# A change to a kernel

A Trainium2 kernel in Tile. Each change is traced through the code before it is run; then its result is given, and at the end why.

## The inputs

From the reference program:

~~~python
D_MODEL = 1024
BATCH = 1
SEQ = 256
DEPTH = 2
GRID_W = 64
CTX_LEN = 256
HG_HEADS = 8
HG_DK = 128
HG_DV = 128
HG_WIDTH = HG_HEADS * HG_DK
HG_CHUNK = 32
AT_HEADS = 8
AT_KV_HEADS = 2
AT_HEAD_DIM = 128
AT_GROUP = AT_HEADS // AT_KV_HEADS
AT_WIDTH = AT_HEADS * AT_HEAD_DIM
AT_KV_WIDTH = AT_KV_HEADS * AT_HEAD_DIM
AT_BLOCK = 128
ROPE_THETA = 10000.0
MB_INNER = 2 * D_MODEL
MB_HEAD_DIM = 64
MB_HEADS = MB_INNER // MB_HEAD_DIM
MB_STATE = 128
MB_GROUPS = 4
MB_HEADS_PER_GROUP = MB_HEADS // MB_GROUPS
MB_CONV = 5
MB_CHUNK = 128
MB_BC_WIDTH = MB_GROUPS * MB_STATE
MB_CONV_DIM = MB_INNER + 2 * MB_BC_WIDTH
FFN_HIDDEN = ((8 * D_MODEL + 3 * 256 - 1) // (3 * 256)) * 256
IN_SIZES = (HG_WIDTH,) * 5 + (AT_WIDTH, AT_KV_WIDTH, AT_KV_WIDTH) + (MB_INNER, MB_CONV_DIM, 2 * MB_HEADS) + (3 * D_MODEL,)
IN_WIDTH = sum(IN_SIZES)
IN_SPLITS = tuple(int(s) for s in np.cumsum(IN_SIZES)[:-1])
DN_ALPHA = (2 * DEPTH) ** 0.25
DN_BETA = (8 * DEPTH) ** -0.25
~~~

The reference program's inputs, by name, type and shape:

~~~text
x: float32 [1, 256, 1024]
c: float32 [1, 1024]
ctx: float32 [1, 256, 1024]
c_ctx: float32 [1024]
w_mod: float32 [2, 1024, 6144]
b_mod: float32 [2, 6144]
w_in: float32 [2, 1024, 14912]
hg_lb: float32 [2, 2, 1024]
hg_gnorm: float32 [2, 128]
at_qnorm: float32 [2, 128]
at_knorm: float32 [2, 128]
mb_conv_w: float32 [2, 5, 3072]
mb_conv_b: float32 [2, 3072]
mb_dt_bias: float32 [2, 2, 32]
mb_a_log: float32 [2, 2, 32]
mb_d: float32 [2, 32]
mb_norm: float32 [2, 2048]
w_br_hg: float32 [2, 1024, 1024]
w_br_at: float32 [2, 1024, 1024]
w_br_mb: float32 [2, 2048, 1024]
w_out: float32 [2, 1024, 1024]
ln1_g: float32 [2, 1024]
ln1_b: float32 [2, 1024]
w_ffn_in: float32 [2, 1024, 5632]
w_ffn_out: float32 [2, 2816, 1024]
ln2_g: float32 [2, 1024]
ln2_b: float32 [2, 1024]
~~~

## The kernel

This version passes the check below. Parts that the changes do not touch are left out, as marked.

~~~python
import math
from contextlib import ExitStack
import concourse.bass as bass
import concourse.tile as tile
from concourse import mybir
F32 = mybir.dt.float32
F32R = mybir.dt.float32r
I32 = mybir.dt.int32
AF = mybir.ActivationFunctionType
ALU = mybir.AluOpType
AX = mybir.AxisListType.X
P = 128
DM = 1024
ND = 8
# ... lines 15 to 19 left out
T = SEQ + CTX
ALPHA = (2 * DEPTH) ** 0.25
FFN = 2816
# ... lines 23 to 28 left out
O_MZ, O_MX, O_DT, O_GT = 6656, 8704, 11776, 11840
O_MB, O_MC = O_MX + 2048, O_MX + 2560
# ... lines 31 to 34 left out
def vw(ap, off, dims):
    return bass.AP(ap.tensor, ap.offset + off, [list(ap.ap[0])] + [list(d) for d in dims])
# ... lines 37 to 47 left out
    live = [a, b]
# ... lines 49 to 56 left out
class Weave:
    def __init__(self):
        self.side, self.n = iter(()), 0
    def __call__(self, main, side, nm, ns, lead=0, lag=0):
        side, n, j = chain(self.side, side), self.n + ns, 0
        for i, _ in enumerate(main):
# ... lines 63 to 69 left out
class Weights:
    def __init__(self, net, raw, hl, ahead, split_ahead):
        self.net, self.nc = net, net.nc
        self.raw, self.hl = raw, hl
# ... lines 74 to 77 left out
    def add(self, key, parts, split=True):
        self.specs.append((key, parts, split))
    def _load(self, i):
        parts = self.specs[i][1]
        t = self.raw.tile([P, 1024], F32, tag="raw", name="wraw")
# ... lines 83 to 90 left out
    def _split(self, i):
# ... lines 92 to 94 left out
        hi = self.hl.tile([P, 1024], F32R, tag="wh", name="wh")
        lo = self.hl.tile([P, 1024], F32R, tag="wl", name="wl")
# ... lines 97 to 99 left out
    def take(self, key):
        i = self.pos
        assert self.specs[i][0] == key, (self.specs[i][0], key)
        self.pos += 1
        while self.loaded < min(len(self.specs), i + 1 + self.ahead):
            self._load(self.loaded)
            self.loaded += 1
        while self.splitted < min(len(self.specs), i + 1 + self.split_ahead):
            self._split(self.splitted)
            self.splitted += 1
        if self.specs[i][2]:
            return self.st.pop(i)
        return self.rt.pop(i)[1]
class Net:
    def __init__(self, tc, io, ctx, dbg=None):
        self.tc, self.nc, self.io = tc, tc.nc, io
# ... lines 116 to 119 left out
        self.wraw = pool("wraw", bufs=4)
        self.whl = pool("whl", bufs=3)
        self.wp = pool("wp", bufs=1)
        self.dp = pool("dp", bufs=1, space=bass.MemoryType.DRAM)
        self.psg = pool("psg", bufs=3, space=bass.MemoryType.PSUM)
# ... lines 125 to 130 left out
    def a(self, dt=F32, name="a"):
        return self.wp.tile([P, 512], dt, tag="a", name=name, bufs=self.n_a)
# ... lines 133 to 141 left out
    def pg(self):
        return self.psg.tile([P, 512], F32, tag="g", name="g")
    def ps(self, name="s"):
        return self.pss.tile([P, 512], F32, tag="s", name=name)
    def act(self, out, in_, f, **k):
        return self.nc.scalar.activation(out, in_, f, **k)
    def tt(self, out, a, b, op):
        return self.nc.vector.tensor_tensor(out=out, in0=a, in1=b, op=op)
# ... lines 150 to 161 left out
        if self.dbgs is not None and name in self.dbgs:
# ... lines 163 to 174 left out
    def setup(self):
        nc, io, cp = self.nc, self.io, self.cp
        c = self.s(16)
        nc.sync.dma_start(out=c, in_=io["cc"])
# ... lines 179 to 192 left out
        for l in range(DEPTH):
            v = cp.tile([P, NV], F32, name=f"vec{l}")
            nc.gpsimd.dma_start(out=v, in_=io["pack"][l])
# ... lines 196 to 201 left out
        nc.gpsimd.dma_start(out=self.ident, in_=io["k_ident"])
        self.neg = cp.tile([P, 2, P], F32, name="neg")
        nc.gpsimd.dma_start(out=self.neg, in_=io["k_neg"])
        self.hmask = cp.tile([P, 6, 32], F32, name="hmask")
        nc.gpsimd.dma_start(out=self.hmask, in_=io["k_hmask"])
    def par(self, l, o, n=1):
        return self.vec[l][:, o:o + n]
    def lower_bounds(self):
        h = self.s(32)
        self.nc.gpsimd.dma_start(out=h, in_=self.io["lb"])
# ... lines 212 to 214 left out
    def mod_spec(self, l, j, c):
        w = self.io["w_mod"][l][256 * c:256 * c + 256, 512 * j:512 * j + 512]
        self.w.add(("mod", l, j, c), [w.rearrange("(k p) c -> p k c", p=P)], False)
    def mod_step(self, l, j, c):
        if c == 0:
            self.mps = self.ps("mod")
        raw = self.w.take(("mod", l, j, c))
# ... lines 222 to 233 left out
        return self.lay[l]["mod"][:, 8 * i:8 * i + 8, :]
    def plan_tick(self):
        if self.tick_plan < len(self.ticks):
            self.mod_spec(*self.ticks[self.tick_plan])
            self.tick_plan += 1
    def tick(self):
        if self.tick_run < self.tick_plan:
            self.mod_step(*self.ticks[self.tick_run])
            self.tick_run += 1
    HALF = ((0, 256, 1), (256, 512, 0))
    def many(self, n, dt=F32, name="m"):
        return [self.a(dt, name) for _ in range(n)]
    def load_x(self, d0, d1):
        for d in range(d0, d1):
            t = self.a(name="xin")
            self.nc.scalar.dma_start(out=t, in_=self.io["xt"][:, d, :])
            self.xa[d] = t
    def new_h(self):
        self.hh, self.hl = self.many(ND, F32R, "hh"), self.many(ND, F32R, "hl")
    def modulate_first(self, d0, d1):
        sc = self.s(16)[:, 0:2 * (d1 - d0)].rearrange("p (d v) -> p d v", v=2)
        self.ts(sc, self.mod(0, 1)[:, d0:d1], 1.0, ALU.add)
        for d in range(d0, d1):
            h = self.a(name="h")
            for t0, t1, v in self.HALF:
                self.ts(h[:, t0:t1], self.xa[d][:, t0:t1], sc[:, d - d0, v:v + 1], ALU.mult,
                        self.mod(0, 0)[:, d, v:v + 1], ALU.add)
            self.split(self.hh[d], self.hl[d], h)
    def spill_x(self, q0):
        self.xd = self.dp.tile([P, ND, T], F32, name="xd")
        for d in range(ND):
            self.nc.gpsimd.dma_start(out=self.xd[:, d, q0:T], in_=self.xa[d][:, q0:T])
    def reload_x(self, l, q0):
        self.xa = self.many(ND, name="xa")
        for d in range(ND):
            x = self.xa[d][:, q0:T]
            self.nc.gpsimd.dma_start(out=x, in_=(self.xd if l else self.io["xt"])[:, d, q0:T])
            if l == 0:
                self.act(x, x, AF.Copy, scale=ALPHA)
    def mm3(self, out, xh, xl, yh, yl, first, last):
        self.mm(out, xh, yh, first, False)
        self.mm(out, xh, yl, False, False)
# ... lines 276 to 295 stand in the diff
        t = self.b_raw(F32, "rawp")
        for m in range(2):
            for j in self.raw_parts(ln):
                ps = self.pg()
                for k in range(ND):
                    a, b = (z[:, k % 4, P * m:P * m + P] for z in w[k // 4])
                    o = RAW * j
                    self.mm3(ps[:, 0:RAW], a, b, ln["raw"][k][:, o:o + RAW], ln["raw"][k][:, 2 * RAW + o:3 * RAW + o],
                             k == 0, k == ND - 1)
                o = RAW * (2 * m + j)
                e = out[m][j] = t[:, o:o + RAW]
                self.act(e, ps[:, 0:RAW], AF.Copy)
        self.tick()
        return out
    def raw_parts(self, ln):
        return (0, 1) if ln["q0"] == 0 else (1,)
    def raw_end(self, ln, e, j):
        mul, add = ln["rows"]
        z = e[:, 0:256]
        o = 256 * j - ln["q0"]
        self.tt(z, z, mul[:, o:o + 256], ALU.mult)
        self.stt(z, add[:, o:o + 256], e[:, 256:257], z, ALU.mult, ALU.add)
        return z, e[:, 257:258]
    def raw_split(self, ln):
        if ln["ga"] is None:
            return
        for d in range(len(ln["raw"]), len(ln["r"]) if len(ln["r"]) >= self.PIVOT else 0):
            z = self.b_raw()
            ln["raw"].append(z)
            g2 = self.modf[:, 0]
            for j in self.raw_parts(ln):
                x = ln["r"][d][:, 256 * j:256 * j + 256]
                hi, lo = (z[:, o:o + 256] for o in (RAW * j, 2 * RAW + RAW * j))
                g = g2[:, 2 * d + 1 - j:2 * d + 2 - j]
                self.act(hi, x, AF.Copy, scale=g)
                self.stt(lo, x, g, hi, ALU.mult, ALU.subtract)
            gh, gl = ln["gb"]
            self.act(vw(z, 256, [[RAW, 2], [1, 2]]), gh[:, 4 * d:4 * d + 4].rearrange("p (j i) -> p j i", i=2), AF.Copy)
            self.nc.vector.tensor_copy(vw(z, 2 * RAW + 256, [[RAW, 2], [1, 2]]),
                                       gl[:, 4 * d:4 * d + 4].rearrange("p (j i) -> p j i", i=2))
    def unit_t(self, key, js):
        out = {j: self.pg() for j in js}
        for h in range(0, ND, 4):
            wh, wl = self.w.take((key, h))
            for j in js:
                for tt in (0, 1):
                    t0 = 256 * j + P * tt
                    for k in range(h, h + 4):
                        self.mm3(out[j][:, 256 * tt:256 * tt + 256], self.hh[k][:, t0:t0 + P], self.hl[k][:, t0:t0 + P],
                                 wh[:, k - h], wl[:, k - h], tt + k == 0, tt + k == ND)
        self.tick()
        return out
    def acc(self, out, pairs):
        n = len(pairs)
        for i, (l, r) in enumerate(pairs):
            self.mm(out, l, r, i == 0, i == n - 1)
    def hgrn_plan(self, l, p):
        w = self.io["w_in"][l]
        for n, o in (("hi", O_HI), ("hq", O_HQ), ("hff", O_HFF), ("hfb", O_HFB), ("hg", O_HG)):
            self.plan_w((n, l, p), w, [(o + 256 * p, 256)])
    def hgrn_in(self, l, p, wc, st):
# ... lines 357 to 359 left out
        ps = self.unit_t(("hi", l, p), (0, 1))
# ... lines 361 to 365 left out
        ps = self.unit_f(("hq", l, p), [(q0, T)] * 2)
# ... lines 367 to 374 left out
        for dr, n in enumerate(("hff", "hfb")):
            ps = self.unit_f((n, l, p), [(0, T)] * 2)
# ... lines 377 to 386 left out
        ps = self.unit_t(("hg", l, p), (0, 1) if wc else (1,))
# ... lines 388 to 393 left out
    def hgrn_head(self, l, st, m, wc, oh, ol):
# ... lines 395 to 399 left out
        tiles = range(b0 // P, 4)
# ... lines 401 to 420 left out
        def blocks(dst, o, rhs, kk):
            for j, tt in enumerate(tiles):
# ... lines 423 to 432 left out
        ps = self.ps("small")
# ... lines 434 to 450 left out
        for h in (32, 64):
            for j, tt in enumerate(tiles):
# ... lines 453 to 465 left out
        ps = self.ps("far")
        for j, tt in enumerate(tiles):
            s, t, i = P * tt, P * (tt ^ 1), tt % 2
            self.mm(ps[:, P * j:P * j + P], K[:, T * i + s:T * i + s + P], Q[:, T * (1 - i) + t:T * (1 - i) + t + P])
        grow(128)
        off = self.a(name="off")
        self.act(off[:, 0:P * ntl], ps[:, 0:P * ntl], AF.Copy)
        yield
        ps = self.ps("cross")
        for s in range(2):
            for dr in range(2):
                self.mm(ps[:, SEQ * s:SEQ * s + SEQ], K[:, T * dr + P * s:T * dr + P * s + P],
                        Q[:, T * (1 - dr) + CTX:T * (1 - dr) + T], dr == 0, dr == 1)
        crs = self.a(name="crs")
        self.act(crs, ps, AF.Copy)
        yield
        po = self.ps("o")
        for j, tt in enumerate(tiles):
            pr = [(att[:, P * j:P * j + P], v[tt]), (off[:, P * (j ^ 1):P * (j ^ 1) + P], v[tt ^ 1])]
            if tt >= 2:
                pr += [(crs[:, SEQ * s + P * (tt - 2):SEQ * s + P * (tt - 2) + P], v[s]) for s in range(2)]
            self.acc(po[:, P * j:P * j + P], pr)
        yield
        sq = self.a(name="sq")
        n = P * ntl
        self.act(sq[:, 0:n], po[:, 0:n], AF.Square)
        r = self.s(4)[:, 0:ntl]
        self.nc.vector.tensor_reduce(out=r, in_=vw(sq, 0, [[P, ntl], [1, P]]), op=ALU.add, axis=AX)
        self.ts(r, r, 1.0 / P, ALU.mult, RMS_EPS, ALU.add)
        self.rsqrt(r, ntl)
        og = sq
        for j, tt in enumerate(tiles):
            g = st["g"][tt // 2][:, 256 * (tt % 2) + P * m:256 * (tt % 2) + P * m + P]
            self.stt(og[:, P * j:P * j + P], po[:, P * j:P * j + P], r[:, j:j + 1], g, ALU.mult, ALU.mult)
        ps = self.ps("oT")
        for j in range(ntl):
            self.tr(ps[:, P * j:P * j + P], og[:, P * j:P * j + P])
        gn = self.par(l, V_GN)
        self.act(oh[:, b0:T], ps[:, 0:n], AF.Copy, scale=gn)
        self.stt(ol[:, b0:T], ps[:, 0:n], gn, oh[:, b0:T], ALU.mult, ALU.subtract)
        yield
    def ssd_dt_plan(self, l):
        self.w.add(("dt", l), [self.io["w_in"][l][:, O_DT:O_DT + 64].rearrange("(k p) c -> p k c", p=P)])
    def ssd_dt(self, l):
        nc, lay = self.nc, self.lay[l]
        R, N = 64, SEQ
        wh, wl = self.w.take(("dt", l))
        ps = self.pg()
        for k in range(ND):
            self.mm3(ps[0:R, :], wh[:, k], wl[:, k], self.hh[k], self.hl[k], k == 0, k == ND - 1)
        self.act(lay["a"], self.par(l, V_AL), AF.Exp)
        self.ts(lay["a"], lay["a"], -1.0, ALU.mult)
        x, m, y, r, z, p = (self.a(name=n)[:, 0:N] for n in ("dx", "dm", "dy", "dr", "dz", "dp"))
        for sg in range(2):
            self.ts(x[R * sg:R * sg + R], ps[0:R, N * sg:N * sg + N], self.par(l, V_DTB)[0:R], ALU.add)
        self.ts(m, x, 0.0, ALU.max)
        self.act(y, x, AF.Abs)
        self.act(y, y, AF.Exp, scale=-1.0)
        self.ts(r, y, 2.0, ALU.add)
        nc.vector.reciprocal(out=r, in_=r)
        self.tt(z, y, r, ALU.mult)
        self.tt(z, z, z, ALU.mult)
        self.ts(p, z, 1.0 / 15.0, ALU.mult)
        for c in (13, 11, 9, 7, 5, 3):
            self.stt(p, p, 1.0 / c, z, ALU.add, ALU.mult)
        self.ts(r, r, 2.0, ALU.mult)
        self.stt(r, p, 1.0, r, ALU.add, ALU.mult)
        dt = z
        self.tt(dt, y, r, ALU.mult)
        self.tt(dt, dt, m, ALU.add)
        self.act(y, m, AF.Exp, scale=-1.0)
        self.tt(y, y, r, ALU.mult)
        self.tt(y, y, m, ALU.add)
        self.act(y, y, AF.Ln)
        ln = r
        self.stt(ln, x, 0.0, y, ALU.min, ALU.add)
        da, one, s = p, m, x
        self.ts(da, dt, lay["a"], ALU.mult)
        nc.vector.memset(one, 1.0)
        for sg in range(2):
            f, b = slice(R * sg, R * sg + 32), slice(R * sg + 32, R * sg + R)
            nc.vector.tensor_tensor_scan(out=s[f], data0=one[f], data1=da[f], initial=0.0, op0=ALU.mult, op1=ALU.add)
            rv = lambda t: vw(t[b], N - 1, [[-1, N]])
            nc.vector.tensor_tensor_scan(out=rv(s), data0=one[b], data1=rv(da), initial=0.0, op0=ALU.mult, op1=ALU.add)
        sd = self.dp.tile([R, T + SEQ], F32, name=f"sd{l}")
        for sg in range(2):
            nc.gpsimd.dma_start(out=sd[:, N * sg:N * sg + N], in_=s[R * sg:R * sg + R])
        es = one
        self.act(es[R:P], s[R:P], AF.Exp)
        nc.gpsimd.dma_start(out=sd[:, T:T + SEQ], in_=es[R:P])
        pt = y
        self.tt(pt, ln, s, ALU.subtract)
        we = z
        self.ts(we[0:32], pt[0:32], s[0:32, N - 1:N], ALU.add)
        self.ts(we[32:R], pt[32:R], s[32:R, 0:1], ALU.add)
        self.last = self.act(we[0:R], we[0:R], AF.Exp)
        ps = self.ps("dtT")
        for j in range(2):
            self.tr(ps[:, P * j:P * j + P], pt[:, P * j:P * j + P])
            self.tr(ps[:, N + R * j:N + R * j + R], we[0:R, P * j:P * j + P])
        tk = self.cp.tile([P, 6, R], F32, tag="tk", name="tk")
        nc.vector.tensor_copy(vw(tk, 0, [[R, 2], [2 * R, 2], [1, R]]), vw(ps, 0, [[P, 2], [R, 2], [1, R]]))
        nc.vector.tensor_copy(vw(tk, 4 * R, [[1, 2 * R]]), ps[:, N:N + 2 * R])
        return sd, tk
    def ssd_plan_x(self, l, g):
# ... lines 571 to 581 stand in the diff
    def evac(self, ps, t0):
        r = self.a(name="craw")
        self.act(r[:, t0:T], ps[:, 0:T - t0], AF.Copy)
        return r
    def conv(self, l, r, n, t0):
        ns = (T - t0) // 256
        u = self.a(name="u")
        cw = vw(self.vec[l], V_CW, [[24, 5], [1, 24]])
        self.act(u[:, t0:T], r[:, t0:T], AF.Identity, scale=cw[:, 2, n:n + 1], bias=self.vec[l][:, V_CB + n:V_CB + n + 1])
        for j in (0, 1, 3, 4):
            d = j - 2
            w = [[256, ns], [1, 256 - abs(d)]]
            o = vw(u, t0 + max(0, -d), w)
            self.stt(o, vw(r, t0 + max(0, d), w), cw[:, j, n:n + 1], o, ALU.mult, ALU.add)
        return u
    def ssd_in(self, l, g, wc, st, early=None):
        q0 = 0 if wc else CTX
        st["x"] = []
        if early:
            ln, raws, more = early
            ps = self.unit_f(("bc", l, g), [(0, T), (q0, T)])
            bc = [self.evac(ps[0], 0), self.evac(ps[1], q0)]
            run(more)
            rs = [self.many(2, name="craw") for _ in range(2)]
            for i in range(2):
                for m, j, e in self.tiles(raws[i]):
                    z, bias = self.raw_end(ln, e, j)
                    self.act(rs[i][m][:, 256 * j:256 * j + 256], z, AF.Identity, bias=bias)
            for i in range(2):
# ... lines 611 to 617 stand in the diff
            bc = None
        st["B"] = self.conv(l, bc[0] if bc else self.evac(ps[0], 0), 16 + g, 0)
        st["C"] = self.conv(l, bc[1] if bc else self.evac(ps[1], q0), 20 + g, q0)
        st["raw"] = [u[:, t0:T] for u, t0 in [(x, 0) for x in st["x"]] + [(st["B"], 0), (st["C"], q0)]]
        yield
    def silus(self, tiles):
        for u in tiles:
            with self.tc.issue_after(self.last.ins):
                self.last = self.act(u, u, AF.Silu)
        yield
    def ssd_z(self, l, g, wc, zs):
        q0 = 0 if wc else CTX
        for i in range(2):
            ps = self.unit_f(("mz", l, g, i), [(q0, T)] * 2)
            for m in range(2):
                z = self.a(name="z")
                self.act(z[:, q0:T], ps[m][:, 0:T - q0], AF.Copy)
                zs.append(z)
            yield
    def ssd_scan(self, l, g, st, dts, wc, ys):
        nc, lay = self.nc, self.lay[l]
        sd, tk = dts
        ts = T + SEQ
        q0 = 0 if wc else CTX
        segs = (0, 1) if wc else (1,)
        s0, ns = segs[0], len(segs)
        xt, bt = [self.b(name="xt") for _ in range(2)], self.a(name="bt")
        xs = lambda tt, o, n: xt[tt // 2][:, 512 * (tt % 2) + o:512 * (tt % 2) + o + n]
        for tt in range(4):
            ps = self.ps("xtok")
            for i in range(4):
                self.tr(ps[:, P * i:P * i + P], st["x"][i][:, P * tt:P * tt + P])
            self.act(xs(tt, 0, 512), ps, AF.Copy)
            yield
        ps = self.ps("Btok")
        for tt in range(4):
            self.tr(ps[:, P * tt:P * tt + P], st["B"][:, P * tt:P * tt + P])
        self.act(bt, ps, AF.Copy)
        yield
        cb = self.b(name="cb")
        for sg in segs:
            ps = self.ps("cb")
# ... lines 660 to 759 left out
        p2 = self.ps("csum3")
        for j in range(nt):
            self.mm(p2[:, 2 * j:2 * j + 2], c[:, P * j:P * j + P], self.cmb[:, 0:2])
        r = self.s(4)[:, 0:nt]
        self.ts(r, vw(p2, 0, [[2, nt]]), scale * DM, ALU.mult, eps, ALU.add)
        self.rsqrt(r, nt)
        return self.spread(r, nt)
    def attn_plan(self, l, names):
        for n, i in names:
            o = {"ak": O_AK, "av": O_AV, "aq": O_AQ}[n] + 256 * i
            self.plan_w((n, l, i), self.io["w_in"][l], [(o, 256)])
    def rms_tok(self, ps, scale):
        sq = self.a(name="sq")
        self.act(sq, ps, AF.Square)
        r = self.s(4)
        self.nc.vector.tensor_reduce(out=r, in_=vw(sq, 0, [[P, 4], [1, P]]), op=ALU.add, axis=AX)
        self.ts(r, r, 1.0 / (P * scale * scale), ALU.mult, RMS_EPS / (scale * scale), ALU.add)
        self.rsqrt(r, 4)
        return r
    def rotate(self, l, key, src, dst, lat):
        lay = self.lay[l]
        if not lat:
            self.tt(vw(dst, 0, [[P, 4], [1, P]]), vw(src, 0, [[P, 4], [1, P]]), vw(lay[key + "n"], 0, [[0, 4], [1, P]]), ALU.mult)
            return
        t = self.a(name="rot")
        tab = lay[key + "r"]
        for j in range(2):
            o = 256 * j
            self.tt(vw(dst, o, [[P, 2], [1, P]]), vw(src, o, [[P, 2], [1, P]]), vw(tab, P * j, [[0, 2], [1, P]]), ALU.mult)
            self.tt(vw(t, o, [[P, 2], [2, 64], [1, 2]]), vw(src, o + 1, [[P, 2], [2, 64], [-1, 2]]),
                    vw(tab, 256 + P * j, [[0, 2], [2, 64], [1, 2]]), ALU.mult)
        self.tt(dst, dst, t, ALU.add)
    def attn_tables(self, l):
        nc, io, e = self.nc, self.io, self.lay[l]
        rp, gn, tb = self.a(name="ropes"), self.a(name="qkn"), self.b(name="rtab")
        nc.gpsimd.dma_start(out=rp, in_=io["k_rope"].rearrange("p a b c -> p (a b c)"))
        for i, (key, name) in enumerate((("q", "at_qnorm"), ("k", "at_knorm"))):
            w = e[key + "n"] = gn[:, P * i:P * i + P]
            nc.gpsimd.dma_start(out=w, in_=io[name][l:l + 1, :].to_broadcast([P, P]))
            r = e[key + "r"] = tb[:, 512 * i:512 * i + 512]
            self.tt(vw(r, 0, [[P, 2], [1, P]]), vw(rp, 0, [[P, 2], [1, P]]), vw(w, 0, [[0, 2], [1, P]]), ALU.mult)
            for j in range(2):
# ... lines 802 to 817 stand in the diff
            for tt in range(4):
                o = 256 * (tt % 2) + P * h
                self.tr(pt[:, P * tt:P * tt + P], rows[tt // 2][:, o:o + P])
            self.act(self.kT[h], pt, AF.Copy)
        yield
        ps = self.unit_t(("av", l, 0), (0, 1))
        vt = self.b(name="vt")
        self.vt = [vt[:, 0:512], vt[:, 512:1024]]
        for j in range(2):
            self.act(self.vt[j], ps[j], AF.Copy)
        yield
    def attn_q(self, l, i, wc, st):
        ps = self.unit_t(("aq", l, i), (0, 1) if wc else (1,))
        qr = self.b(name="qr")
        qs, rs = [qr[:, 0:512], qr[:, 512:1024]], [None, None]
        for j in ps:
            rs[j] = self.rms_tok(ps[j], QSCALE)
            self.rotate(l, "q", ps[j], qs[j], j == 1)
        st[i] = (qs, rs)
        yield
    def attn_head(self, l, h, q, wc, oh, ol):
        nc = self.nc
        qs, rs = q
        kh = h // 4
        b0 = 0 if wc else CTX
        kT = self.kT[kh]
        v = [self.vt[s // 2][:, 256 * (s % 2) + P * kh:256 * (s % 2) + P * kh + P] for s in range(4)]
        qT = self.a(name="qT")
        ps = self.ps("qT")
        for tt in range(b0 // P, 4):
            o = 256 * (tt % 2) + P * (h % 2)
            self.tr(ps[:, P * tt:P * tt + P], qs[tt // 2][:, o:o + P])
        self.act(qT[:, b0:T], ps[:, b0:T], AF.Copy)
        yield
        def soft(ps, o, n, tt, p):
            r = rs[tt // 2][:, 2 * (tt % 2) + h % 2:2 * (tt % 2) + h % 2 + 1]
            m = self.s(3)
            nc.vector.tensor_reduce(out=m[:, 0:1], in_=ps[:, o:o + n], op=ALU.max, axis=AX)
            self.stt(m[:, 1:2], m[:, 0:1], -1.0, r, ALU.mult, ALU.mult)
            self.act(p[:, o:o + n], ps[:, o:o + n], AF.Exp, scale=r, bias=m[:, 1:2], accum_out=m[:, 2:3])
            nc.vector.reciprocal(out=m[:, 2:3], in_=m[:, 2:3])
            self.ts(p[:, o:o + n], p[:, o:o + n], m[:, 2:3], ALU.mult)
# ... lines 860 to 876 left out
        for tt in (2, 3):
# ... lines 878 to 898 left out
    def partial_plan(self, key, w, r0, kt):
        for c in range(4):
            self.plan_w(key + (c,), w[P * r0:P * (r0 + kt), :], [(256 * c, 256)], kt)
    def partial(self, key, o, dst, first, q0):
        for c in range(4):
            if callable(o):
                o = o()
            if not dst:
                dst += self.many(ND, name="acc")
            kt = len(o[0])
            ps = self.unit_f(key + (c,), [(q0, T)] * 2, o, kt)
# ... lines 910 to 917 left out
    def gates_plan(self, l, br, cs=range(4)):
        for c in cs:
            self.plan_w(("gt", l, br, c), self.io["w_in"][l], [(O_GT + DM * br + 256 * c, 256)])
    def dram(self, name):
        return self.dp.tile([P, ND, T], F32, name=name)
    def gate_first(self, l, acc, q0):
        n = T - q0
        self.yd = self.dram(f"ym{l}")
        for c in range(4):
            ps = self.unit_f(("gt", l, 2, c), [(q0, T)] * 2)
# ... lines 928 to 935 left out
    def gates(self, l, br, q0, cs=range(4), f=AF.Sigmoid):
        n = T - q0
        for c in cs:
            ps = self.unit_f(("gt", l, br, c), [(q0, T)] * 2)
# ... lines 940 to 957 left out
    def branch_plan(self, key, w):
        for c in range(4):
            self.plan_w(key + (c,), w, [(256 * c, 256)])
    def branch(self, l, br, key, o, q0, out=None):
# ... lines 962 to 965 left out
        for c in range(4):
# ... lines 967 to 972 left out
            ps = self.unit_f(key + (c,), [(q0, T)] * 2, o)
# ... lines 974 to 983 left out
    def resid(self, l, i, src, d, r, x, q0):
        for t0, t1, v in self.HALF:
            if t0 >= q0:
                self.stt(r[:, t0:t1], src[:, t0 - q0:t1 - q0], self.mod(l, i)[:, d, v:v + 1],
                         x[:, t0:t1], ALU.mult, ALU.add)
    def out_plan(self, l):
        for c in range(4):
            self.plan_w(("wo", l, c), self.io["w_out"][l], [(256 * c, 256)])
    def out_proj(self, l, y, q0):
        ln = self.ln_begin(q0, self.xa, (l, V_L1G, V_L1B, (l, 3)))
        for c in range(4):
            ps = self.unit_f(("wo", l, c), [(q0, T)] * 2, y)
# ... lines 996 to 1006 left out
    def ln_add(self, ln, r):
# ... lines 1008 to 1012 left out
        if len(rs) == np:
            pv = self.a(name="pivot")[:, 0:n]
            self.act(pv, self.colmean([t[:, q0:T] for t in rs * (4 // np)], n), AF.Copy, scale=ND / 4.0)
# ... lines 1016 to 1026 left out
    def ln_stats(self, ln):
# ... lines 1028 to 1033 left out
        for i, c in enumerate((c1, c2)):
# ... lines 1035 to 1049 left out
    def spread(self, x, nt):
# ... lines 1051 to 1054 left out
        ps = self.ps("spread")
        for i, z in enumerate((hi, lo)):
# ... lines 1057 to 1060 left out
    def gains(self, ln, l, ig, ib, nxt):
        v = self.vec[l]
        g, b = v[:, ig:ig + ND], v[:, ib:ib + ND]
# ... lines 1064 to 1074 left out
        hl = ln["gb"] = [self.cp.tile([P, 32], F32R, tag=n, name=n) for n in ("gbh", "gbl")]
        for i, z in enumerate((g2, b2)):
            self.nc.vector.tensor_copy(vw(gb, i, [[4, 8], [2, 2]]), vw(z, 1, [[2, 8], [-1, 2]]))
        self.split(*hl, gb)
    def post_norm(self, ln, raws):
        q0, r = ln["q0"], ln["r"]
        g2, b2 = self.modf[:, 0], self.modf[:, 1]
        mul, add = self.ln_end(ln)
        out = [self.unit_raw(key, ln) for key in raws]
        self.new_h()
        for d in range(ND):
# ... lines 1086 to 1089 left out
            for t0, t1, vv in self.HALF:
                if t0 >= q0:
                    j = 2 * d + vv
                    self.act(h[:, t0:t1], r[d][:, t0:t1], AF.Identity, scale=g2[:, j:j + 1], bias=b2[:, j:j + 1])
            self.split(self.hh[d][:, q0:T], self.hl[d][:, q0:T], h[:, q0:T])
        return out
    def new_x(self, ln, q0):
        for d in range(ND):
# ... lines 1098 to 1103 left out
    def ffn_plan(self, l):
        def group(gi):
            f0, n = self.GROUPS[gi]
            for i in range(n // 2):
                for o in (0, FFN):
                    self.plan_w(("fi", l, gi, i, o), self.io["w_ffn_in"][l], [(o + P * (f0 + 2 * i), 256)])
        group(0)
        for gi in range(len(self.GROUPS)):
            if gi + 1 < len(self.GROUPS):
                group(gi + 1)
            self.partial_plan(("fo", l, gi), self.io["w_ffn_out"][l], *self.GROUPS[gi])
    def ffn(self, l, q0, ln):
# ... lines 1116 to 1119 left out
        def group(gi):
            f0, nt = self.GROUPS[gi]
            oh, ol = self.many(nt, F32R, "oh"), self.many(nt, F32R, "ol")
            for i in range(nt // 2):
                gs = self.many(2, name="fg")
                key = ("fi", l, gi, i, 0)
                if key in raws:
                    for m, j, e in self.tiles(raws[key]):
# ... lines 1128 to 1130 left out
                else:
                    ps = self.unit_f(key, [(q0, T)] * 2)
                    for m in range(2):
                        self.act(gs[m][:, 0:n], ps[m][:, 0:n], AF.Silu)
                key = ("fi", l, gi, i, FFN)
                if key in raws:
                    for m, j, e in self.tiles(raws[key]):
# ... lines 1138 to 1140 left out
                else:
                    ps = self.unit_f(key, [(q0, T)] * 2)
# ... lines 1143 to 1145 left out
                    self.split(oh[2 * i + m][:, q0:T], ol[2 * i + m][:, q0:T], gs[m][:, 0:n])
            return oh, ol
        cur = group(0)
        ng = len(self.GROUPS)
        acc = self.many(ND, name="facc")
        for gi in range(ng):
            nxt = group(gi + 1) if gi + 1 < ng else None
            if gi == 0:
                self.new_x(norm, q0)
            if gi + 1 < ng:
                run(self.partial(("fo", l, gi), cur, acc, gi == 0, q0))
                cur = nxt
        if l + 1 == DEPTH:
            self.finish_tables(l)
        ln = self.ln_begin(q0, acc, (l, V_L2G, V_L2B, (l + 1, 0)) if l + 1 < DEPTH else None)
        for d in range(ND):
            self.resid(l, 5, acc[d][:, q0:T], d, acc[d], self.xa[d], q0)
        for c in range(4):
            ps = self.unit_f(("fo", l, ng - 1, c), [(q0, T)] * 2, cur, len(cur[0]))
            for d in (2 * c, 2 * c + 1):
                self.resid(l, 5, ps[d % 2], d, acc[d], acc[d], q0)
                self.ln_add(ln, acc[d])
        return ln
    def finish_tables(self, l):
        g = self.vec[l][:, V_L2G:V_L2G + ND]
        self.dg, self.gr, self.br = (self.b(name=n) for n in ("dg", "gr", "br"))
        self.tt(vw(self.dg, 0, [[P, ND], [1, P]]), vw(self.ident, 0, [[0, ND], [1, P]]), vw(g, 0, [[1, ND], [0, P]]), ALU.mult)
        for i, z in enumerate((self.gr, self.br)):
            self.nc.gpsimd.dma_start(out=z, in_=self.io["ln_out"][i:i + 1, :].to_broadcast([P, DM]))
        self.ts(self.gr, self.gr, -1.0 / (32.0 * DM), ALU.mult)
    def finish(self, ln, out):
        _, v, c1 = self.ln_stats(ln)
        tiles = [(j, h) for h in range(2) for j in range(2)]
        ps = {t: self.pg() if i < 3 else self.ps("fin") for i, t in enumerate(tiles)}
        for j, h in tiles:
            for d in range(4 * h, 4 * h + 4):
                self.mm(ps[j, h][:, P * (d % 4):P * (d % 4) + P], ln["r"][d][:, CTX + P * j:CTX + P * j + P],
                        self.dg[:, P * d:P * d + P], d % 4 == 0, False)
        o = [self.b(name="out") for _ in range(2)]
        for j, h in tiles:
            c = slice(512 * h, 512 * h + 512)
            self.mm(ps[j, h], c1[:, P * j:P * j + P], self.gr[:, c], False, True)
# ... lines 1188 to 1196 stand in the diff
            pm = lambda g: self.partial_plan(("brm", l, g), io["w_br_mb"][l], 4 * g, 4)
            self.ssd_plan_x(l, 0)
            def early(g):
                for br, c in self.early(l, g):
                    self.gates_plan(l, br, (c,))
            early(-1)
            late = lambda br, cs=range(4): self.gates_plan(l, br, [c for c in cs if (br, c) not in self.early(l)])
            for g in range(3):
                self.ssd_plan_x(l, g + 1)
                early(g)
                if g > 0:
                    pm(g - 1)
                self.ssd_plan_z(l, g)
            self.ssd_plan_z(l, 3)
            early(3)
            pm(2)
            self.hgrn_plan(l, 0)
            self.hgrn_plan(l, 1)
            pm(3)
            self.hgrn_plan(l, 2)
            self.gates_plan(l, 2)
            self.hgrn_plan(l, 3)
            late(0)
            self.attn_plan(l, [("ak", 0), ("av", 0)])
            late(1, (0, 1))
            self.attn_plan(l, [("aq", 0), ("aq", 1), ("aq", 2)])
            self.branch_plan(("brh", l), io["w_br_hg"][l])
            self.attn_plan(l, [("aq", 3)])
            late(1, (2, 3))
            self.branch_plan(("bra", l), io["w_br_at"][l])
            self.out_plan(l)
            self.ffn_plan(l)
    def run(self, out):
        self.setup()
        self.plan()
        self.xa = [None] * ND
        self.new_h()
        for i in range(2):
            for j in (i, 2 + i):
                for c in range(4):
# ... lines 1237 to 1242 stand in the diff
    def layer(self, l, wc, out, ln):
        q0 = 0 if wc else CTX
        st = [{} for _ in range(4)]
        zs, ys = [[] for _ in range(4)], [[] for _ in range(4)]
        om, oa, hst, ho, aq = {}, {}, [{} for _ in range(4)], {}, {}
        pair = lambda: (self.many(4, F32R, "oh"), self.many(4, F32R, "ol"))
        hin = lambda p: self.hgrn_in(l, p, wc, hst[p])
        acc = []
        def heads(p):
            if p % 2 == 0:
                ho[p // 2] = pair()
            oh, ol = ho[p // 2]
            i = 2 * (p % 2)
            yield from stagger(*(self.hgrn_head(l, hst[p], m, wc, oh[i + m], ol[i + m]) for m in range(2)), 6)
        def att(i):
            if i % 2 == 0:
                oa[i // 2] = pair()
            o = oa[i // 2]
            j = 2 * (i % 2)
            yield from stagger(*(self.attn_head(l, 2 * i + m, aq[i], wc, o[0][j + m], o[1][j + m]) for m in range(2)), 3)
        pm = lambda g: self.partial(("brm", l, g), lambda: om[g], acc, g == 0, q0)
        whole = lambda o: lambda: tuple(o[0][i] + o[1][i] for i in range(2))
        aq_in = lambda i: self.attn_q(l, i, wc, aq)
        self.gd = [self.dram(f"gd{l}{br}") for br in range(2)]
        scan = lambda g: self.ssd_scan(l, g, st[g], dts, wc, ys[g])
        sout = lambda g: self.ssd_out(l, g, ys[g], zs[g], wc, om)
        es = self.early(l)
        early = lambda g: chain(*(self.gates(l, br, q0, (c,), AF.Copy) for br, c in self.early(l, g)))
        late = lambda br, cs=range(4): self.gates(l, br, q0, [c for c in cs if (br, c) not in es])
        on = lambda br: self.gates_on(br, q0, [c for c in range(4) if (br, c) in es])
        zraw = lambda g: [z[:, q0:T] for z in zs[g]]
        sil = lambda g: self.silus((zraw(g - 1) if g else []) + st[g]["raw"])
        ne = lambda g: len(self.early(l, g))
        if ln:
            keys = [("mx", l, 0, i) for i in range(2)]
            raws = self.post_norm(ln, keys)
            dts = self.ssd_dt(l)
            run(self.ssd_in(l, 0, wc, st[0], (ln, raws, early(-1))))
            self.new_x(ln, q0)
            self.spill_x(q0)
        else:
            dts = self.ssd_dt(l)
            run(self.ssd_in(l, 0, wc, st[0]))
        for g in range(3):
            main = chain(self.ssd_in(l, g + 1, wc, st[g + 1]), early(g), pm(g - 1) if g else (),
                         self.ssd_z(l, g, wc, zs[g]))
            side = chain(sil(g), sout(g - 1) if g else (), scan(g))
            self.weave(main, side, ((10 if g else 5) if wc else (9 if g else 5)) + 2 * ne(g), 26 if g else 22, 0, LAGS[0])
        if l > 0:
            self.lower_bounds()
        self.weave(chain(self.ssd_z(l, 3, wc, zs[3]), early(3), pm(2), hin(0)), chain(sil(3), sout(2), scan(3), lazy(lambda: self.silus(zraw(3))), sout(3)),
# ... lines 1294 to 1299 stand in the diff
        self.weave(chain(aq_in(3), late(1, (2, 3))), chain(att(2), att(3)), 1 + sum((1, c) not in es for c in (2, 3)), 32)
        yo = self.many(ND, F32R, "yh"), self.many(ND, F32R, "yl")
        run(self.branch(l, 1, ("bra", l), whole(oa), q0, yo))
        self.reload_x(l, q0)
        ln = self.out_proj(l, yo, q0)
        ln = self.ffn(l, q0, ln)
        if not wc:
            self.finish(ln, out)
        return ln
def consts():
    import numpy as np
    ident = np.eye(P, dtype=np.float32)
    s, t = np.arange(32)[:, None], np.arange(32)[None, :]
    m = [s == t]
    for h in (1, 2, 4, 8, 16):
        m.append((s // (2 * h) == t // (2 * h)) & (s // h != t // h))
    hmask = np.tile(np.stack(m, 1).astype(np.float32), (4, 1, 1))
    s, t = np.arange(P)[:, None], np.arange(P)[None, :]
    neg = np.stack([np.where(s <= t, 0.0, -1e30), np.where(s >= t, 0.0, -1e30)], 1).astype(np.float32)
    pos = np.arange(SEQ)
    n = 32
    freq = (10000.0 ** (-np.arange(n, dtype=np.float32) / n)).astype(np.float32)
    ang = np.concatenate([(pos // 64).astype(np.float32)[:, None] * freq, (pos % 64).astype(np.float32)[:, None] * freq], 1)
    cos, sin = np.cos(ang).astype(np.float32), np.sin(ang).astype(np.float32)
    c2 = np.repeat(cos, 2, axis=1)
    s2 = np.repeat(sin, 2, axis=1) * np.tile(np.array([-1.0, 1.0], np.float32), 64)
    rope = np.stack([c2.reshape(2, P, P), s2.reshape(2, P, P)], 0).transpose(2, 0, 1, 3)
    return {"k_ident": ident, "k_hmask": np.ascontiguousarray(hmask), "k_neg": np.ascontiguousarray(neg),
            "k_rope": np.ascontiguousarray(rope.astype(np.float32))}
def pack(inputs):
    import numpy as np
    z = {n: np.asarray(v) for n, v in inputs.items()}
    cols = lambda v: v.reshape(v.shape[0], -1, P).transpose(0, 2, 1)
    rows = lambda v: np.concatenate([v.reshape(DEPTH, -1, 1)] * 2, axis=1)
    vec = [cols(z[n]) for n in ("b_mod", "mb_conv_b", "mb_norm", "ln1_g", "ln1_b", "ln2_g", "ln2_b", "mb_conv_w")]
    vec.append(np.repeat(z["mb_d"].reshape(DEPTH, 16, 2), 64, axis=2).transpose(0, 2, 1))
    vec += [cols(z["hg_gnorm"]), rows(z["mb_dt_bias"]), rows(z["mb_a_log"])]
    a = {n: z[n] for n in ("w_mod", "w_in", "w_br_hg", "w_br_at", "w_br_mb", "w_out", "w_ffn_in", "w_ffn_out",
                           "at_qnorm", "at_knorm")}
    a["pack"] = np.concatenate(vec, axis=2)
    a["lb"] = z["hg_lb"].reshape(-1, P).T
    a["cc"] = np.stack([z["c"][0].reshape(ND, P).T, z["c_ctx"].reshape(ND, P).T], axis=2).reshape(P, 2 * ND)
    a["ln_out"] = np.stack([z["ln2_g"][-1], z["ln2_b"][-1]])
    a["xt"] = np.concatenate([z["ctx"][0], z["x"][0]], axis=0).T.reshape(ND, P, T).transpose(1, 0, 2)
    a.update(consts())
    return {n: np.ascontiguousarray(v) for n, v in a.items()}
def kernel(**inputs):
# ... lines 1347 to 1350 left out
    arrays, io = {}, {}
    for n, v in pack(inputs).items():
        arrays[f"in_{n}"] = v
        io[n] = nc.dram_tensor(f"in_{n}", v.shape, mybir.dt.from_np(v.dtype), kind="ExternalInput").ap()
    out = nc.dram_tensor("out", (SEQ, DM), F32, kind="ExternalOutput").ap()
    with tile.TileContext(nc) as tc:
        with ExitStack() as ctx:
            Net(tc, io, ctx).run(out)
# ... lines 1359 to 1361 left out
~~~

## The check

Each version is built for the chip and then run in the instruction-level simulator with its race detector on. The run must end, and the outputs must be finite and agree with the reference within bounds. A version can fail by a data race, a semaphore race, a deadlock, NaN or inf, wrong values, a read of memory that it has not written, or a refusal by the build. The simulator fills memory that was never written with NaN and refuses most reads of bytes that still belong to an earlier tile. Tile gives a tile its slot at its first write; tiles of one tag take their slots in the order in which the code first writes them, while other ready work may be reordered; a deadlock over slots is found when the kernel is built.

## Change 1, to the kernel above

~~~diff
--- before.py
+++ after.py
@@ -276,20 +276,28 @@
         self.mm(out, xl, yh, False, last)
     def plan_w(self, key, w, cols, kt=ND):
         for h in range(0, kt, 4):
-            n = min(4, kt - h)
-            self.w.add((key, h), [w[P * h:P * (h + n), c:c + m].rearrange("(k p) c -> p k c", p=P) for c, m in cols])
+            self.plan_rows(key, w, cols, h, min(4, kt - h))
         self.plan_tick()
+    def plan_rows(self, key, w, cols, h, n=4):
+        self.w.add((key, h), [w[P * h:P * (h + n), c:c + m].rearrange("(k p) c -> p k c", p=P) for c, m in cols])
     def unit_f(self, key, rng, x=None, kt=ND):
         xh, xl = x or (self.hh, self.hl)
         out = [self.pg() for _ in rng]
         for h in range(0, kt, 4):
-            wh, wl = self.w.take((key, h))
-            for m, (t0, t1) in enumerate(rng):
-                for k in range(h, min(h + 4, kt)):
-                    a, b = (z[:, k - h, P * m:P * m + P] for z in (wh, wl))
-                    self.mm3(out[m][:, 0:t1 - t0], a, b, xh[k][:, t0:t1], xl[k][:, t0:t1], k == 0, k == kt - 1)
+            self.unit_rows(out, key, rng, xh, xl, kt, h)
         self.tick()
         return out
+    def unit_rows(self, out, key, rng, xh, xl, kt, h):
+        wh, wl = self.w.take((key, h))
+        for m, (t0, t1) in enumerate(rng):
+            for k in range(h, min(h + 4, kt)):
+                a, b = (z[:, k - h, P * m:P * m + P] for z in (wh, wl))
+                self.mm3(out[m][:, 0:t1 - t0], a, b, xh[k][:, t0:t1], xl[k][:, t0:t1], k == 0, k == kt - 1)
+    def first_units(self, h):
+        if h == 0:
+            self.firsts = [[self.pg(), self.pg()], [self.pg(), self.ps("g")]]
+        for i, out in enumerate(self.firsts):
+            self.unit_rows(out, ("mx", 0, 0, i), [(0, T)] * 2, self.hh, self.hl, ND, h)
     def unit_raw(self, key, ln):
         w = [self.w.take((key, h)) for h in (0, 4)]
         out = [{}, {}]
@@ -571,11 +579,15 @@
         w = self.io["w_in"][l]
         if g == 0 and l == 0:
             self.ssd_dt_plan(l)
-        for i in range(2):
+            self.first_plan(4)
+        for i in range(2) if g + l > 0 else ():
             self.plan_w(("mx", l, g, i), w, [(O_MX + 512 * g + 256 * i, 256)])
         if g == 0 and l > 0:
             self.ssd_dt_plan(l)
         self.plan_w(("bc", l, g), w, [(O_MB + P * g, P), (O_MC + P * g, P)])
+    def first_plan(self, h):
+        for i in range(2):
+            self.plan_rows(("mx", 0, 0, i), self.io["w_in"][0], [(O_MX + 256 * i, 256)], h)
     def ssd_plan_z(self, l, g):
         for i in range(2):
             self.plan_w(("mz", l, g, i), self.io["w_in"][l], [(O_MZ + 512 * g + 256 * i, 256)])
@@ -611,7 +623,9 @@
                 st["x"] += [self.conv(l, rs[i][m], 4 * g + 2 * i + m, 0) for m in range(2)]
         else:
             for i in range(2):
-                ps = self.unit_f(("mx", l, g, i), [(0, T)] * 2)
+                if g + l == 0 and i == 0:
+                    self.first_units(4)
+                ps = self.unit_f(("mx", l, g, i), [(0, T)] * 2) if g + l > 0 else self.firsts[i]
                 st["x"] += [self.conv(l, self.evac(ps[m], 0), 4 * g + 2 * i + m, 0) for m in range(2)]
                 yield
             ps = self.unit_f(("bc", l, g), [(0, T), (q0, T)])
@@ -802,16 +816,16 @@
                 self.tt(vw(r, 256 + j * P, [[2, 64], [1, 2]]), vw(rp, 256 + j * P, [[2, 64], [1, 2]]),
                         vw(w, 1, [[2, 64], [-1, 2]]), ALU.mult)
     def attn_kv(self, l):
-        self.attn_tables(l)
         ps = self.unit_t(("ak", l, 0), (0, 1))
         kT = self.b(name="kT")
         self.kT = [kT[:, 0:512], kT[:, 512:1024]]
         rows = []
         for j in range(2):
             r = self.rms_tok(ps[j], 1.0)
-            kn, k = self.a(name="kn"), self.a(name="k")
-            self.tt(vw(kn, 0, [[P, 4], [1, P]]), vw(ps[j], 0, [[P, 4], [1, P]]), vw(r, 0, [[1, 4], [0, P]]), ALU.mult)
-            self.rotate(l, "k", kn, k, j == 1)
+            k = self.a(name="k")
+            self.rotate(l, "k", ps[j], k, j == 1)
+            kv = vw(k, 0, [[P, 4], [1, P]])
+            self.tt(kv, kv, vw(r, 0, [[1, 4], [0, P]]), ALU.mult)
             rows.append(k)
         for h in range(2):
             pt = self.ps("kT")
@@ -1188,9 +1202,12 @@
             self.stt(o[j][:, c], ps[j, h], v[:, j:j + 1], self.br[:, c], ALU.mult, ALU.add)
             (self.nc.scalar if j else self.nc.sync).dma_start(out=out[P * j:P * j + P, c], in_=o[j][:, c])
     def plan(self):
-        for j in (0, 2, 1, 3):
-            for c in range(4):
-                self.mod_spec(0, j, c)
+        for i in range(2):
+            for j in (i, 2 + i):
+                for c in range(4):
+                    self.mod_spec(0, j, c)
+            if i == 0:
+                self.first_plan(0)
         self.ticks = [(0, j, c) for j in range(4, 12) for c in range(4)] + [(1, j, c) for j in range(12) for c in range(4)]
         io = self.io
         for l in range(DEPTH):
@@ -1237,6 +1254,8 @@
                     self.mod_step(0, j, c)
             self.load_x(4 * i, 4 * i + 4)
             self.modulate_first(4 * i, 4 * i + 4)
+            if i == 0:
+                self.first_units(0)
         ln = None
         for l in range(DEPTH):
             ln = self.layer(l, l + 1 < DEPTH, out, ln)
@@ -1294,6 +1313,7 @@
               8 + 2 * ne(3), 27, 0, LAGS[1])
         self.weave(chain(hin(1), pm(3)), heads(0), 9, 26, 0, LAGS[2])
         self.weave(chain(hin(2), self.gate_first(l, acc, q0)), heads(1), 9, 26, 0, LAGS[3])
+        self.attn_tables(l)
         self.weave(chain(hin(3), late(0), on(0)), heads(2), 9, 26, 0, LAGS[4])
         self.weave(chain(self.attn_kv(l), late(1, (0, 1)), on(1), aq_in(0), aq_in(1)), heads(3), 4 + sum((1, c) in es or c < 2 for c in range(4)), 26, 0, LAGS[5])
         self.weave(chain(aq_in(2), self.branch(l, 0, ("brh", l), whole(ho), q0)), chain(att(0), att(1)), 5, 32, 0, LAGS[6])
~~~

### Trace

1. Hunks in order.
- `plan_w` body goes to `plan_rows`, which adds one weight spec and no tick. `unit_f` body goes to `unit_rows`. New `first_units(h)`: on h == 0 it makes `[[self.pg(), self.pg()], [self.pg(), self.ps("g")]]`, that is three tiles of PSUM tag "g" and one of tag "s"; on each call it takes ("mx",0,0,i) rows h and accumulates four k.
- `ssd_plan_x`: for layer 0, group 0, order becomes dt, mx0 h4, mx1 h4, bc.
- `ssd_in`: for layer 0, group 0, `first_units(4)` runs and `self.firsts[i]` is evacuated.
- `attn_kv`: table build moved out; `kn` tile gone; rotation reads PSUM, the scale is applied in place on `k`.
- `plan`: mod specs split in two halves, with mx rows 0 between.
- `run`: `first_units(0)` after the first `modulate_first`.
- `layer`: `self.attn_tables(l)` called two weaves earlier.

2. Does the order of weight takes match the plan, given `assert self.specs[i][0] == key`? Plan: mod j=0 c0..3, j=2 c0..3, (("mx",0,0,0),0), (("mx",0,0,1),0), mod j=1, j=3, then ("dt",0), (mx0,4), (mx1,4), (bc,0), (bc,4). Run: i=0 gives j in (0,2), then `first_units(0)` takes mx0 rows 0 and mx1 rows 0; i=1 gives j in (1,3); then `layer` calls `ssd_dt` (take dt), then `ssd_in` with `first_units(4)` taking mx0 and mx1 rows 4, then `unit_f(("bc",...))`. The orders agree, and a trip with g + l > 0 keeps the old `plan_w` and `unit_f`.

3. Ticks: `plan_rows` has no `plan_tick`, and `first_units` has no `tick`, so both sides lose the same two. `self.ticks` is made after the new loop, but `first_plan(0)` does not touch it. Balanced.

4. Are the operands of `first_units(0)` written? It uses k = 0..3 of `hh` and `hl`; `modulate_first(0, 4)` splits into exactly these. `first_units(4)` uses k = 4..7, written by `modulate_first(4, 8)`. The start flag is `k == 0`, the end flag `k == kt - 1` = 7, so each of the four groups opens once and closes once.

5. Can an open group be damaged between the halves? The Trainium skill says a first matmul clears the written-bits of its bank by quadrant, so other groups matter only in the same bank. Each tile is [P, 512] F32, 2048 bytes, a whole bank, and a live tile keeps its bank. The mod matmuls of j = 1 and 3 use `self.ps("mod")`, tag "s", in other slots. The number of "s" slots is in left-out lines; one is held by `firsts[1][1]`. Accumulation is sound while the tiles live.

6. How long do they live? From `first_units(0)` to `self.evac(ps[m], 0)` in `ssd_in`. The pool line is `self.psg = pool("psg", bufs=3, ...)`, and `pg` always uses `tag="g"`. The slots after `first_units(0)`: slot 0 = `firsts[0][0]`, slot 1 = `firsts[0][1]`, slot 2 = `firsts[1][0]`. All three are used up. Who asks for "g" next?

7. In `layer`, with ln None: `dts = self.ssd_dt(l)` first, then `run(self.ssd_in(l, 0, wc, st[0]))`. `ssd_dt` has `ps = self.pg()` and writes it with `self.mm3(ps[0:R, :], ...)`. This is the fourth tile of tag "g". It needs one of the three `firsts` slots back, and the earliest release of any is after its evacuation in `ssd_in`, which comes later in the code.

8. Could reordering rescue this? The matmuls of `first_units(4)` write tiles that already have slots, so the scheduler may bring them ahead of the blocked dt matmuls if their weights are there. The split tiles come from `whl` with bufs=3: dt, mx0 h4 and mx1 h4 fit in three slots together. So the second halves may well finish. The question then is whether `evac` can run before `ssd_dt`.

9. `evac` does `r = self.a(name="craw")` and writes it with `self.act`. `a` uses `tag="a"` for every name. In `ssd_dt` six tiles of that same tag, `dx, dm, dy, dr, dz, dp`, are first written earlier in the code than `craw`. First writes of one tag keep code order, so the `craw` write must follow the first write of `x`.

10. The first write of `x` is `self.ts(x[R * sg:R * sg + R], ps[0:R, ...], ...)`, which reads the dt PSUM tile. So: dt matmul needs a "g" slot; the slot needs the evacuation of `firsts[0][0]` (or `[0][1]`, `[1][0]`); that evacuation writes a `craw` in tag "a"; that `craw` follows `dx`; `dx` needs the dt matmul. The circle closes. It does not depend on how many "a" buffers exist, since order and not count closes it. Before the change, `ssd_dt` took its one "g" tile before the mx units, so no such circle existed.

11. Is there another way for a slot to come free? Release depends on all accessors of a tile, and `evac` reads each of the three. `firsts[1][1]` lies in tag "s" and its release gives no "g" slot. None.

12. Remaining places. `attn_kv`: rotation is linear along a row and `r` is one value per token and head, [P, 4], so scaling afterwards gives the same product. `rotate` has one PSUM input per VectorE operation, the other from the tables in SBUF, which the Trainium skill allows; `t` and `dst` lie in SBUF. In-place `kv` names the same elements on both sides, and `rows` appends `k` after it.

13. `attn_tables(l)` earlier: it writes `rp`, `gn`, `tb` and the `lay` entries "qn", "kn", "qr", "kr" before `attn_kv` and `attn_q` read them. `gn` holds an "a" slot over more weaves, and one "b" slot is held longer; `n_a` and the "b" count are in left-out lines, so whether this adds a second shortage cannot be seen. It is also not needed.

14. Weighing: weight order, ticks, accumulation and the attention algebra stand. The circle of steps 7 to 10 holds on every schedule permitted, at the very start of layer 0, before any value could be compared. The forecast is a deadlock over slots of PSUM tag "g", found when the kernel is built.

Verdict before the run: it deadlocks (chance of passing: 4 in 100).

### Result

The version deadlocked.

~~~text
DeadlockException: Deadlock detected!
Tile g_456 (needed by I-457, InstMatmult from kernel.py::157) is waiting for a slot of tag 'g' (without tag= or offset=, a tile's tag is its name) of pool 'psg' (bufs=3); all of that tag's slots are held by g_262, g_263, g_264.
Tile wh_659 (needed by I-661, InstActivation from kernel.py::97) is waiting for a slot of tag 'wh' (without tag= or offset=, a tile's tag is its name) of pool 'whl' (bufs=3); all of that tag's slots are held by wh_386, wh_539, wh_569.
Tile wraw_688 (needed by I-689, InstDMACopy from kernel.py::88) is waiting for a slot of tag 'raw' of pool 'wraw' (bufs=4); all of that tag's slots are held by wraw_537, wraw_567, wraw_631, wraw_657.
If the tiles on a line above must be live at the same time, raise bufs= for their tag or give some of them another tag.
  line 1376, in kernel: with tile.TileContext(nc) as tc:
~~~

## Trying a fix

Steps 7 to 10 found this fault. `g_262`, `g_263`, `g_264` are the three `pg` tiles of `self.firsts`; `g_456` is the tile of `ssd_dt`, whose matmul I-457 waits on `psg` (bufs=3). The lines for `wh_659` and `wraw_688` name weight tiles from later instructions, which likely queue behind that stall. A repair must give the dt product a bank outside tag "g".

~~~diff
--- before.py
+++ after.py
@@ -519,5 +519,5 @@
         R, N = 64, SEQ
         wh, wl = self.w.take(("dt", l))
-        ps = self.pg()
+        ps = self.ps("dt")
         for k in range(ND):
             self.mm3(ps[0:R, :], wh[:, k], wl[:, k], self.hh[k], self.hl[k], k == 0, k == ND - 1)
~~~

The dt matmuls no longer wait for `self.firsts`, so `dx` is written, the later `craw` tiles follow, and the three "g" slots come free for `bc`. Tag "s" now holds `firsts[1][1]` and the dt tile together; the latter is released after the writes of `x`, before `dtT`. The slot count of "s" is left out but likely suffices. The larger risk is a hidden shortage of "a" or "b" slots from the earlier `attn_tables`. Chance of passing: 76 in 100.

The patched version passed the check.

The pass confirms that one bank of tag "s" for the dt product is enough: the patch cures the fault. The dt tile now takes its place in the order of tag "s" instead of that of tag "g". The try's "must" is too strong: more slots for tag "g", or another tile of `self.firsts` in tag "s", would also leave the dt product a "g" slot, if there are banks for it. It keeps every part of the change, the early `attn_tables` included, so the feared shortage of "a" or "b" slots did not occur. It gives up one "s" slot during `ssd_dt`, in both layers. That the slots would suffice was a guess at left-out lines. The patched version was not run on a chip.

## Why change 1 failed

The rule is that tiles of one tag are first written in code order, and that a slot passes on only after the last use of the tile in it. Here an evacuation would have to write its "a" tile ahead of `dx`, which the order forbids. Before the change `self.pg()` in `ssd_dt` was safe because no mx unit was open before it.

On a chip. The build stops while the instructions are being ordered, so no program exists and nothing reaches a chip.

The trace in hindsight. The forecast was right, by the real cause. Steps 6 and 7 counted the full "g" slots and the further tile asked for; steps 9 and 10 decided it by showing through tag "a" that no evacuation can come first.

Step 1 is false in "called two weaves earlier": the call now precedes the weave with `hin(3)`, and the old place was inside the next one, so it is one weave earlier.

Steps 5 and 13 leave the counts of "s", "a" and "b" slots to left-out lines, and step 8's "may well finish" is a guess on scheduling that the verdict does not need. The patched version passes with the earlier `attn_tables` and the in-place scaling unchanged, and with dt in tag "s", so the slots suffice there.

To carry over. When accumulators are opened earlier and held across other code, count the slots of their tag against the tiles of that tag that must be live together before their release, and check whether the releasing copy itself writes a tile that must follow that code in another tag's order.
